# A change to a kernel

A Trainium2 kernel in raw Bass. Each change is traced through the code before it is run; then its result is given, and at the end why.

## The inputs

From the reference program:

~~~python
D_MODEL = 2048
BATCH = 1
SEQ = 512
DEPTH = 2
DEC_BATCH = 8
DEC_SEQ = 8
PAST_LEN = 1024
PAGE_SIZE = 128
N_A_LAYERS = DEPTH // 2
N_B_LAYERS = DEPTH - N_A_LAYERS
D_CONV = D_MODEL
CONV_WIDTH = 3
N_HEADS = 16
Q_LORA_RANK = 512
KV_LORA_RANK = 512
QK_NOPE_DIM = 128
QK_ROPE_DIM = 64
V_HEAD_DIM = 128
D_ATTN = N_HEADS * V_HEAD_DIM
SOFTMAX_SCALE = (QK_NOPE_DIM + QK_ROPE_DIM) ** -0.5
ROPE_THETA = 10000.0
RMS_EPS = 1e-6
Q_BLOCK = 128
kernel_name = "yoco_shortconv_mla_step"
_drawn_inputs = setup_inputs
def setup_inputs(seed: int = 0) -> dict:
    key = jax.random.key(seed)
    ks = jax.random.split(key, 26)
    f32 = jnp.float32
    n_pages = PAST_LEN // PAGE_SIZE
    n_used = DEC_BATCH * n_pages
    n_pool = n_used + max(1, n_used // 4)
    nrm = lambda k, shape, s: jax.random.normal(k, shape, f32) * s
    page_table = jax.random.permutation(ks[0], n_pool)[:n_used].reshape(DEC_BATCH, n_pages).astype(jnp.int32)
    return {
        'x_prompt': nrm(ks[1], (BATCH, SEQ, D_MODEL), 1.0),
        'x_sample': nrm(ks[2], (DEC_BATCH, DEC_SEQ, D_MODEL), 1.0),
        'state_conv': nrm(ks[3], (N_A_LAYERS, DEC_BATCH, CONV_WIDTH - 1, D_CONV), 1.0),
        'cache_ckv': nrm(ks[4], (n_pool, PAGE_SIZE, KV_LORA_RANK), 1.0),
        'cache_kpe': nrm(ks[5], (n_pool, PAGE_SIZE, QK_ROPE_DIM), 1.0),
        'page_table': page_table,
        'c_prompt': nrm(ks[6], (BATCH, D_MODEL), 1.0),
        'c_sample': nrm(ks[7], (DEC_BATCH, D_MODEL), 1.0),
        'w_ada': nrm(ks[8], (DEPTH, D_MODEL, 3 * D_MODEL), 0.5 * D_MODEL ** -0.5),
        'b_ada': nrm(ks[9], (DEPTH, 3 * D_MODEL), 0.02),
        'g_pre': 1.0 + nrm(ks[10], (DEPTH, D_MODEL), 0.02),
        'g_post': 1.0 + nrm(ks[11], (DEPTH, D_MODEL), 0.02),
        'conv_w_in': nrm(ks[12], (N_A_LAYERS, D_MODEL, 4 * D_CONV), D_MODEL ** -0.5),
        'conv_w': nrm(ks[13], (N_A_LAYERS, CONV_WIDTH, D_CONV), CONV_WIDTH ** -0.5),
        'conv_w_out': nrm(ks[14], (N_A_LAYERS, D_CONV, D_MODEL), D_CONV ** -0.5),
        'kv_g_in': 1.0 + nrm(ks[15], (D_MODEL,), 0.02),
        'kv_w_down': nrm(ks[16], (D_MODEL, KV_LORA_RANK + QK_ROPE_DIM), D_MODEL ** -0.5),
        'kv_g_latent': 1.0 + nrm(ks[17], (KV_LORA_RANK,), 0.02),
        'kv_w_up': nrm(ks[18], (KV_LORA_RANK, N_HEADS, QK_NOPE_DIM + V_HEAD_DIM), KV_LORA_RANK ** -0.5),
        'mla_w_in': nrm(ks[19], (N_B_LAYERS, D_MODEL, Q_LORA_RANK + D_ATTN), D_MODEL ** -0.5),
        'mla_g_q': 1.0 + nrm(ks[20], (N_B_LAYERS, Q_LORA_RANK), 0.02),
        'mla_w_uq': nrm(ks[21], (N_B_LAYERS, Q_LORA_RANK, N_HEADS * (QK_NOPE_DIM + QK_ROPE_DIM)), Q_LORA_RANK ** -0.5),
        'mla_w_out': nrm(ks[22], (N_B_LAYERS, D_ATTN, D_MODEL), D_ATTN ** -0.5),
    }
def setup_inputs(seed=0):
    import zlib
    import numpy as np
    out = dict(_drawn_inputs(seed))
    spreads = {}
    factors = {'g_post': 7.071, 'kv_g_in': 2.749, 'kv_g_latent': 2.977, 'mla_g_q': 8.0}
    for name, (base, spread) in spreads.items():
        noise = np.random.default_rng([zlib.crc32(name.encode()), seed]).standard_normal(out[name].shape)
        drawn = base * np.exp(spread * noise) if base else spread * noise
        out[name] = __import__('jax').numpy.asarray(drawn.astype(out[name].dtype))
    for name, factor in factors.items():
        out[name] = (out[name] * factor).astype(out[name].dtype)
    return out
~~~

## The kernel

This version passes the check below. Parts that the changes do not touch are left out, as marked.

~~~python
from contextlib import ExitStack
import numpy as np
import concourse.bass as bass
from concourse import mybir
F32 = mybir.dt.float32
F32R = mybir.dt.float32r
I32 = mybir.dt.int32
ALU = mybir.AluOpType
ACT = mybir.ActivationFunctionType
AX = mybir.AxisListType
P = 128
D = 2048
KT = D // P
TP = 512
NB, NS = 8, 8
TS = NB * NS
T = TP + TS
HALF = T // 2
H = 16
R = 512
CT = R // P
NOPE, ROPE, VD = 128, 64, 128
# ... lines 23 to 26 left out
SCALE = (NOPE + ROPE) ** -0.5
EPS = 1e-6
NEG = -1e30
# ... lines 30 to 42 stand in the diff
W_END = W_OUT + KT * 2
PGT = CT * P + PAGE
# ... lines 45 to 53 left out
class Chunk:
    def __init__(self, c, k=0, i=None):
        self.c, self.k, self.i = c, k, i
    def __add__(self, d):
        return Chunk(self.c + d, self.k, self.i)
    def at(self, d=0):
        return self.c + d if self.i is None else self.i * self.k + (self.c + d)
    @property
    def slot(self):
        return self.c % 2
    def turns(self):
        return self.c // 2 + 1 if self.i is None else self.i * (self.k // 2) + (self.c // 2 + 1)
def build(nc, wstream, adastream, x_in, small_in, cos_in, sin_in, pages, ptab, wk_in, wv_in,
          y_out, cst_out, ckv_out, kpe_out, x1_park):
    with ExitStack() as ctx:
# ... lines 69 to 72 left out
        def at(name, off, shape, dt=F32):
            n = int(np.prod(shape[1:]))
            assert off + n <= arena_floats, (name, off + n)
            return nc.alloc_sbuf_tensor_at(name, shape, dt, offset=base + 4 * off)
        def place(n):
            off = top[0]
            top[0] += (n + 7) // 8 * 8
            assert top[0] <= arena_floats, top[0]
            return off
        def sem(name):
            return ctx.enter_context(nc.semaphore(name))
        xo = place(KT * T)
        X = at("x_residual", xo, [P, KT * T])
# ... lines 86 to 89 left out
        QNH = at("q_latent_hi", xo + 4608, [P, CT * T], F32R)
# ... lines 91 to 104 stand in the diff
        QN = at("q_nope", po + 8192, [P, G, T])
        V = at("values", po + 10496, [P, QT, G * VD])
        QLAT = at("q_lat", po + 12544, [P, CT, NB, P])
# ... lines 108 to 115 left out
        ADA_RING = at("ada_ring", ao, [P, 4, CH])
        COS = at("cos", ao, [P, T])
        SIN = at("sin", ao + T, [P, T])
        WK = at("wk_ring", ao, [P, 2, CT * P])
        CKV = at("latent", ao + 2 * T, [P, CT * T])
        KPE = at("k_rope", ao + 2 * T + CT * T, [P, T])
        MOD = at("mod", place(96 * NM), [P, 96, NM])
        SM = at("small", place(SMALL), [P, SMALL])
        AT = at("mod_scale", place(KT * NM), [P, KT, NM])
        CST = at("conv_state", place(KT * 18), [P, KT * 18])
        PART = at("ada_part", place(AB), [P, AB])
        MX = at("row_stats", place(24), [P, 24])
        PTB = at("page_ids", place(NB * NPG), [1, NB * NPG], I32)
        R0 = at("rstd0", place(T), [P, T])
# ... lines 130 to 132 left out
        R1 = at("rstd1", uo, [P, T])
        to = place(3 * T)
        T1 = at("tmp1", to, [P, T])
        T2 = at("tmp2", to + T, [P, T])
# ... lines 137 to 139 left out
        RS = [R0, R1]
        TT = [T1, T2]
        PS = ctx.enter_context(nc.psum_tensor("ps", [P, 8, 512], F32))
        def small(name, lo=0, n=None):
            o, w = _C[name]
            return SM[:, o + lo:o + (w if n is None else lo + n)]
        ident = small("ident")
        def pair(p, rows=P):
            return PS[0:rows, 2 * p:2 * p + 2, 0:HALF]
        def halves(ap):
            return ap.rearrange("p (a n) -> p a n", a=2)
        def toks(ap):
            return ap.rearrange("p (b t) -> p b t", b=NB)
        raw_landed = [sem(f"raw_landed{i}") for i in range(2)]
# ... lines 154 to 160 stand in the diff
        var_ready, root_ready = sem("var_ready"), sem("root_ready")
        xsq_ready, xsq_used = [sem(f"xsq_ready{i}") for i in range(2)], [sem(f"xsq_used{i}") for i in range(2)]
# ... lines 163 to 169 stand in the diff
        h1_raw, h1_hi, h1_ready = sem("h1_raw"), sem("h1_hi"), sem("h1_ready")
        ckv_ready, kpe_ready = sem("ckv_ready"), sem("kpe_ready")
        qa_sq, qa_sq_used, qa_evac = ([sem(f"{k}{i}") for i in range(2)] for k in ("qa_sq", "qa_sq_used", "qa_evac"))
        z1_evac = [sem(f"z1_evac{i}") for i in range(2)]
        qn_raw, qn_hi, qn_ready = sem("qn_raw"), sem("qn_hi"), sem("qn_ready")
        rope_evac, qr_ready, ck_hi, ck_ready = sem("rope_evac"), sem("qr_ready"), sem("ck_hi"), sem("ck_ready")
# ... lines 176 to 181 left out
        sq_ready, sqk_done, new_done, new_evac = sem("sq_ready"), sem("sqk_done"), sem("new_done"), sem("new_evac")
        s_bias, s_exp, s_norm = sem("s_bias"), sem("s_exp"), sem("s_norm")
        str_done, spt_v, spt_a, spv_done, ols_ready, olt_done, olt_evac = (
            sem(n) for n in ("str_done", "spt_v", "spt_a", "spv_done", "ols_ready", "olt_done", "olt_evac"))
# ... lines 186 to 203 stand in the diff
            sp.dma_start(SM[:, :], small_in).then_inc(small_landed, 16)
            for q in range(4):
# ... lines 206 to 223 stand in the diff
                    q, j = k // 4, k % 4
# ... lines 225 to 233 stand in the diff
            sp.wait_ge(gate_done, KT)
            sp.dma_start(cst_out, CST[:, :]).then_inc(stored, 16)
            with sp.Fori(0, (W_KV - W_COUT) // 2) as i:
                for k in range(2):
                    load_w(Chunk(W_COUT + 2 + k, 2, i))
            for n in range(W_KV + 2, W_MLA + 2):
                load_w(Chunk(n))
                if n == W_KV + 3:
                    sp.wait_ge(x1_ready, KT)
                    sp.dma_start(x1_park, X[:, :]).then_inc(x_parked, 16)
            with sp.Fori(0, (W_ROPE - W_MLA) // 2) as i:
                for k in range(2):
                    load_w(Chunk(W_MLA + 2 + k, 2, i))
# ... lines 247 to 294 left out
            sp.wait_ge(olt_evac, NB)
            sp.dma_start(X[:, :], x1_park).then_inc(x1_back, 16)
            with sp.Fori(0, (W_END - W_OUT - 2) // 2) as i:
# ... lines 298 to 316 stand in the diff
                per = kts // split
                last = None
                for q in range(split):
# ... lines 320 to 333 left out
                    for kk in range(per):
                        k = q * per + kk
                        for a in range(2):
                            last = pe.matmul(PS[0:cols, 2 * p + a, 0:HALF], WL[:, c.slot, kk * cols:(kk + 1) * cols],
# ... lines 338 to 350 stand in the diff
                pe.wait_ge(ada_part, n)
                if before is not None:
                    pe.wait_ge(mod_done, before)
                for q in range(2):
                    last = pe.matmul(PS[:, bank, q * NM:(q + 1) * NM], PART[:, q * P:(q + 1) * P], small("sel"),
                                     start=True, stop=True)
                last.then_inc(ada_sel, 1)
# ... lines 358 to 364 left out
            def add_squares(ready, used, k, n):
                pe.wait_ge(ready[k % 2], k // 2 + 1)
                for a in range(2):
                    last = pe.matmul(PS[:, 6 + a, 0:HALF], small("ones"), TT[k % 2][:, a * HALF:(a + 1) * HALF],
                                     start=(k == 0), stop=(k == n - 1), skip_group_check=True)
                last.then_inc(used[k % 2] if k < n - 1 else stat_done, 1)
            pe.wait_ge(small_landed, 16)
# ... lines 372 to 395 stand in the diff
                        pe.wait_ge(s["evac"][j], i)
                        tile(Chunk(w0 + 2 * j, 4, i), j, ready=ready if j == 0 else None)
                column_sums(s["sq_used"], KT // 2)
            pe.wait_ge(z_ready, KT)
# ... lines 400 to 418 stand in the diff
                    tile(Chunk(W_MLA + 2 * j, 4, i), j, ready=h1_ready if j == 0 else None)
# ... lines 420 to 430 left out
                pe.wait_ge(z1_evac[j], H // 2)
# ... lines 432 to 439 stand in the diff
                        pe.wait_ge(w_lo_ready, n.at(1))
                    for k in range(CT):
# ... lines 442 to 448 stand in the diff
                                                     stop=(w is WL and k == CT - 1))
                last.then_inc(w_used, 1)
            pe.wait_ge(rope_evac, H // G)
# ... lines 452 to 620 left out
                    last.then_inc(so_done, 1)
# ... lines 622 to 632 stand in the diff
                act.activation(r[:, :], r[:, :], ACT.Sqrt).then_inc(root_ready, 1)
            act.wait_ge(small_landed, 16)
            act.activation(small("c"), small("c"), ACT.Silu).then_inc(silu_c, 1)
            for k in range(KT):
                if k % 4 == 0:
                    act.wait_ge(x_landed[k // 4], 16)
                if k >= 2:
# ... lines 640 to 647 stand in the diff
                for k in range(KT):
# ... lines 649 to 658 stand in the diff
                        act.wait_ge(u_done, m)
                        act.activation(halves(T1[:, :]), pair(0), ACT.Copy).then_inc(c_ready, 1)
# ... lines 661 to 665 left out
            def project_out(w0, s, ahead):
                def body(i, n, split):
                    for j in range(2):
# ... lines 669 to 675 left out
                        dst = B1[:, bass.ds(i * (2 * T) + j * T, T)]
# ... lines 677 to 684 left out
            for k in range(KT):
                act.wait_ge(x1_ready, k + 1)
# ... lines 687 to 702 stand in the diff
                act.activation(TT[t % 2][:, :], CKV[:, t * T:(t + 1) * T], ACT.Square).then_inc(kv_sq, 1)
# ... lines 704 to 798 left out
        def _(dve):
            steps = [0, None]
            def step(ins):
                ins.then_inc(dve_step, 1)
                steps[0] += 1
                if steps[1] is None:
                    dve.wait_ge(dve_step, steps[0])
                else:
                    i, per, first = steps[1]
                    dve.wait_ge(dve_step, (i - first) * per + steps[0] if first else i * per + steps[0])
            def copy(out, in_):
                return dve.tensor_scalar(out, in_, 1.0, None, ALU.mult)
            def loop(first, end, per, body):
                before = steps[0]
                with dve.Fori(first, end) as i:
                    steps[1] = (i, per, first)
                    body(i)
# ... lines 816 to 844 stand in the diff
                dve.wait_ge(hi_done, n)
                c = slice(k * T, (k + 1) * T)
# ... lines 847 to 874 stand in the diff
                dve.tensor_tensor(UP[:, 2:2 + HALF], PS[:, 2, 0:HALF], T1[:, 0:HALF], ALU.mult)
                dve.tensor_tensor(UP[:, 2 + HALF:2 + TP], PS[:, 3, 0:TP - HALF], T1[:, HALF:TP], ALU.mult)
                dve.tensor_tensor(US[:, :, 2:2 + NS], toks(PS[:, 3, TP - HALF:HALF]), toks(T1[:, TP:T]), ALU.mult).then_inc(u_done, 1)
# ... lines 878 to 881 left out
                for k in range(3):
# ... lines 883 to 886 left out
                    else:
                        dve.scalar_tensor_tensor(out=ACC[:, 0:TP], in0=UP[:, k:k + TP], scalar=w, in1=ACC[:, 0:TP],
# ... lines 889 to 951 stand in the diff
            rstd(4, R)
# ... lines 953 to 980 left out
            for k in range(CT):
                dve.wait_ge(ck_hi, k + 1)
                dve.tensor_tensor(CKL[:, k * TP:(k + 1) * TP], CKV[:, k * T:k * T + TP],
                                  CKH[:, k * TP:(k + 1) * TP].bitcast(F32), ALU.subtract).then_inc(ck_ready, 1)
# ... lines 985 to 992 stand in the diff
                    r, c = ROPE * (j % 2), (2 * g + j // 2) * TP
# ... lines 994 to 1087 left out
            def sample_gate(i):
                for s in range(2):
                    dve.wait_ge(so_done, i * 2 + (s + 1))
                    o = B1[:, bass.ds(i * (2 * T) + (s * T + TP), TS)]
                    o = o.rearrange("p (b t) -> p b t", b=NB)
                    mine = PS[:, 4 + s, 0:P].rearrange("p (b t) -> p b t", b=NB)[:, :, s * NS:(s + 1) * NS]
# ... lines 1094 to 1102 stand in the diff
    import concourse.bacc as bacc
    from concourse.bass_utils import run_bass_kernel_spmd
# ... lines 1105 to 1110 left out
    def tiles(a):
        return a.reshape(-1, P, a.shape[-1]).transpose(1, 0, 2).reshape(P, -1)
    def chunks(w, kts, cols):
# ... lines 1114 to 1119 stand in the diff
    nope = uq[:, :, :NOPE].reshape(R, -1)
# ... lines 1121 to 1124 left out
    v_chunks = chunks(up_v, 2, 512).reshape(H // G, 2, P, CH)
# ... lines 1126 to 1132 stand in the diff
    ada = np.concatenate([w_ada[0], w_ada[1]], axis=1)
# ... lines 1134 to 1147 left out
        np.eye(P, dtype=np.float32), np.ones((P, P), np.float32), sel, mask, mask8], axis=1)
# ... lines 1149 to 1159 left out
    ins = {"wstream": wstream, "adastream": adastream, "x_in": tiles(x), "small_in": small_in, "cos_in": cos_in,
           "sin_in": sin_in, "pages": pages, "ptab": page_table.reshape(1, -1).astype(np.int32), "wk_in": wk, "wv_in": wv}
# ... lines 1162 to 1178 left out
~~~

## The check

Each version is built for the chip and then run in the instruction-level simulator with its race detector on. The run must end, and the outputs must be finite and agree with the reference within bounds. A version can fail by a data race, a semaphore race, a deadlock, NaN or inf, wrong values, a read of memory that it has not written, or a refusal by the build. The simulator fills memory that was never written with NaN and refuses most reads of bytes that still belong to an earlier tile.

## Change 1, to the kernel above

~~~diff
--- before.py
+++ after.py
@@ -30,13 +30,16 @@
 G = 4
 QT = TP // P
 CH = 1024
+CH3 = 2 * 3 * P
 NM = NB + 1
 AB = 256
 ADA0 = 2 * D // AB
-W_CONV = 0
-W_COUT = W_CONV + 4 * KT * 2
+ON_POOL = range(2, KT, 3)
+W_THREE = KT // 2
+W_CONV = W_THREE + 2
+W_COUT = W_CONV + 8 * (KT - 1)
 W_KV = W_COUT + KT * 2
-W_MLA = W_KV + 2 * CT + 1
+W_MLA = W_KV + W_THREE + 2 + 1
 W_ROPE = W_MLA + 2 * (CT + H)
 W_GRP = W_ROPE + H // G
 W_OUT = W_GRP + 6 * (H // G)
@@ -91,14 +94,16 @@
         QNL = at("q_latent_lo", xo + 6912, [P, CT * T], F32R)
         OLS = at("sample_out_latent", xo, [P, R])
         CKN = at("new_latent", xo + 512, [NS, R])
-        B1 = at("tiles", place(KT * T), [P, KT * T])
+        bo = place(KT * T)
+        B1 = at("tiles", bo, [P, KT * T])
+        HX = at("h_ring", bo, [P, 4 * T])
+        ADA_FIRST = at("ada_first_ring", bo + KT * T - 4 * CH, [P, 4, CH])
         WR = at("w_raw", place(2 * CH), [P, 2, CH])
         WH = at("w_hi", place(2 * CH), [P, 2, CH], F32R)
         WL = at("w_lo", place(2 * CH), [P, 2, CH], F32R)
         po = place(2 * KT * T)
         OH = at("operand_hi", po, [P, KT * T], F32R)
         OL = at("operand_lo", po + KT * T, [P, KT * T], F32R)
-        ADA_FIRST = at("ada_first_ring", po, [P, 8, CH])
         CKH = at("latent_hi", po, [P, CT * TP], F32R)
         CKL = at("latent_lo", po + 2048, [P, CT * TP], F32R)
         QPA = at("q_rope_all", po + 4096, [P, (H // 2) * TP])
@@ -154,7 +159,7 @@
         w_hi_ready, w_lo_ready, w_used = sem("w_hi_ready"), sem("w_lo_ready"), sem("w_used")
         small_landed, x_landed = sem("small_landed"), [sem(f"x_landed{i}") for i in range(4)]
         rope_landed, ptab_landed = sem("rope_landed"), sem("ptab_landed")
-        ada0_landed = [sem(f"ada0_landed{i}") for i in range(8)]
+        ada0_landed = [sem(f"ada0_landed{i}") for i in range(4)]
         ada_landed = [sem(f"ada_landed{i}") for i in range(4)]
         ada_used, ada_part, ada_sel, mod_done = sem("ada_used"), sem("ada_part"), sem("ada_sel"), sem("mod_done")
         silu_c, stat_done = sem("silu_c"), sem("stat_done")
@@ -163,7 +168,7 @@
         h_raw, h_hi, h_ready = sem("h_raw"), sem("h_hi"), sem("h_ready")
         c_ready, u_done, z_ready, gate_done = sem("c_ready"), sem("u_done"), sem("z_ready"), sem("gate_done")
         y_hi, y_ready = sem("y_hi"), sem("y_ready")
-        co = {k: [sem(f"co_{k}{i}") for i in range(2)] for k in ("sq", "sq_used", "evac")}
+        co = {k: [sem(f"co_{k}{i}") for i in range(2)] for k in ("sq", "sq_used", "evac", "scaled")}
         x1_ready, x1sq, x1sq_used = sem("x1_ready"), [sem(f"x1sq{i}") for i in range(2)], [sem(f"x1sq_used{i}") for i in range(2)]
         xg_hi, xg_ready, x_parked = sem("xg_hi"), sem("xg_ready"), sem("x_parked")
         kv_evac, kv_sq, kv_sq_used = sem("kv_evac"), sem("kv_sq"), sem("kv_sq_used")
@@ -186,18 +191,20 @@
         wv_landed = [sem(f"wv_landed{i}") for i in range(2)]
         so_done, so_evac = sem("so_done"), sem("so_evac")
         o_hi, o_ready = sem("o_hi"), sem("o_ready")
-        wo = {k: [sem(f"wo_{k}{i}") for i in range(2)] for k in ("sq", "sq_used", "evac")}
-        x1_back, yout_ready = sem("x1_back"), sem("yout_ready")
+        wo = {k: [sem(f"wo_{k}{i}") for i in range(2)] for k in ("sq", "sq_used", "evac", "scaled")}
+        x1_back, out_rstd = sem("x1_back"), sem("out_rstd")
+        normed, normed_pool = sem("normed"), sem("normed_pool")
+        yout_ready, yout_pool = sem("yout_ready"), sem("yout_pool")
         dve_step = sem("dve_step")
         stored = sem("stored")
         block = ctx.enter_context(nc.Block())
         @block.sync
         def _(sp):
-            def load_w(n):
+            def load_w(n, width=CH):
                 if n.i is not None or n.c >= 2:
                     sp.wait_ge(w_lo_ready, n.at(-1))
-                src = wstream[bass.ds(n.at(), 1), :, :].rearrange("a p n -> p (a n)")
-                sp.dma_start(WR[:, n.slot, :], src).then_inc(raw_landed[n.slot], 16)
+                src = wstream[bass.ds(n.at(), 1), :, 0:width].rearrange("a p n -> p (a n)")
+                sp.dma_start(WR[:, n.slot, 0:width], src).then_inc(raw_landed[n.slot], 16)
             def load_ada(blk, j, dst, landed):
                 src = adastream[bass.ds(blk, 1), bass.ds(j, 1), :, :].rearrange("a b p n -> p (a b n)")
                 sp.dma_start(dst, src).then_inc(landed, 16)
@@ -206,18 +213,26 @@
                 w = KT * T // 4
                 sp.dma_start(X[:, q * w:(q + 1) * w], x_in[:, q * w:(q + 1) * w]).then_inc(x_landed[q], 16)
             sp.dma_start(PTB[:, :], ptab).then_inc(ptab_landed, 16)
-            load_w(Chunk(0))
-            load_w(Chunk(1))
-            for q in range(2):
-                for j in range(4):
-                    load_ada(q, j, ADA_FIRST[:, 4 * q + j, :], ada0_landed[4 * q + j])
-            with sp.Fori(1, ADA0 // 2) as i:
-                for q in range(2):
+            load_w(Chunk(0), CH3)
+            load_w(Chunk(1), CH3)
+            for i in range(ADA0 // 2):
+                for q, (dst, landed) in enumerate(((ADA_FIRST, ada0_landed), (ADA_RING, ada_landed))):
                     for j in range(4):
-                        sp.wait_ge(ada_used, i * 8 + (4 * q + j + 1 - 8))
-                        load_ada(i * 2 + q, j, ADA_FIRST[:, 4 * q + j, :], ada0_landed[4 * q + j])
+                        if i:
+                            sp.wait_ge(ada_used, i * 8 + (4 * q + j + 1 - 8))
+                        load_ada(i + q * (ADA0 // 2), j, dst[:, j, :], landed[j])
+                if i:
+                    load_w(Chunk(i + 1), CH3 if i + 1 < W_THREE else CH)
             for j in range(4):
+                sp.wait_ge(ada_used, 4 * (ADA0 - 1) + j + 1)
                 load_ada(ADA0, j, ADA_RING[:, j, :], ada_landed[j])
+            load_w(Chunk(W_CONV - 1))
+            for k in range(8):
+                if k in (2, 5):
+                    load_w(Chunk(W_CONV + k // 3))
+                q, j = k // 4, k % 4
+                sp.wait_ge(ada_used, 4 * ADA0 + 4 * q + j + 1)
+                load_ada(ADA0 + 1 + q, j, ADA_RING[:, j, :], ada_landed[j])
             def conv_loads(m, n, last):
                 for k in range(8):
                     load_w(n + k)
@@ -225,9 +240,9 @@
                     if q == 0 or not last:
                         sp.wait_ge(ada_used, m * 8 + (4 * ADA0 + 4 * q + j + 1))
                         load_ada(m * 2 + (ADA0 + 1 + q), j, ADA_RING[:, j, :], ada_landed[j])
-            with sp.Fori(0, KT - 1) as m:
-                conv_loads(m, Chunk(2, 8, m), False)
-            conv_loads(KT - 1, Chunk(2 + 8 * (KT - 1)), True)
+            with sp.Fori(1, KT - 1) as m:
+                conv_loads(m, Chunk(W_CONV - 8 + 2, 8, m), False)
+            conv_loads(KT - 1, Chunk(W_COUT - 8 + 2), True)
             sp.wait_ge(ada_used, 4 * 48)
             sp.dma_start(COS[:, :], cos_in).then_inc(rope_landed, 16)
             sp.dma_start(SIN[:, :], sin_in).then_inc(rope_landed, 16)
@@ -298,19 +313,41 @@
                 for k in range(2):
                     load_w(Chunk(W_OUT + 2 + k, 2, i))
             for kt in range(KT):
-                sp.wait_ge(yout_ready, kt + 1)
+                pooled = len([t for t in ON_POOL if t <= kt])
+                if kt in ON_POOL:
+                    sp.wait_ge(yout_pool, pooled)
+                else:
+                    sp.wait_ge(yout_ready, kt + 1 - pooled)
                 sp.dma_start(y_out[:, kt * T:(kt + 1) * T], X[:, kt * T:(kt + 1) * T]).then_inc(stored, 16)
             sp.wait_ge(stored, 16 * (3 + KT))
         @block.gpsimd
         def _(pool):
-            def rest(n):
+            def rest(n, width=CH):
                 pool.wait_ge(w_hi_ready, n.at(1))
-                pool.tensor_tensor(WL[:, n.slot, :], WR[:, n.slot, :], WH[:, n.slot, :].bitcast(F32),
+                pool.tensor_tensor(WL[:, n.slot, 0:width], WR[:, n.slot, 0:width], WH[:, n.slot, 0:width].bitcast(F32),
                                    ALU.subtract).then_inc(w_lo_ready, 1)
-            with pool.Fori(0, W_END // 2) as i:
+            with pool.Fori(0, W_THREE // 2) as i:
+                rest(Chunk(0, 2, i), CH3)
+                rest(Chunk(1, 2, i), CH3)
+            with pool.Fori(W_THREE // 2, W_END // 2) as i:
                 rest(Chunk(0, 2, i))
                 rest(Chunk(1, 2, i))
             rest(Chunk(W_END - 1))
+            pool.wait_ge(x1_back, 16)
+            pool.wait_ge(wo["scaled"][0], KT // 2)
+            pool.wait_ge(wo["scaled"][1], KT // 2)
+            pool.wait_ge(out_rstd, 1)
+            tiles = list(ON_POOL)
+            def add(n):
+                c = slice(tiles[n] * T, (tiles[n] + 1) * T)
+                pool.wait_ge(normed_pool, n + 1)
+                pool.tensor_tensor(X[:, c], X[:, c], B1[:, c], ALU.add).then_inc(yout_pool, 1)
+            for n, t in enumerate(tiles):
+                c = slice(t * T, (t + 1) * T)
+                pool.tensor_tensor(B1[:, c], B1[:, c], R1[:, :], ALU.mult).then_inc(normed_pool, 1)
+                if n:
+                    add(n - 1)
+            add(len(tiles) - 1)
         @block.tensor
         def _(pe):
             def tile(n, p, ready=None, each=None, hi=OH, lo=OL, kts=KT, cols=P, split=2):
@@ -338,13 +375,30 @@
                                              hi[:, k * T + a * HALF:k * T + (a + 1) * HALF],
                                              start=False, stop=(k == kts - 1))
                     last.then_inc(w_used, 1)
-            def ada_block(ring, slots, landed, turns, bank):
+            def three_tiles(n, i, ready, each=None):
+                for w in (WH, WL):
+                    pe.wait_ge(w_hi_ready if w is WH else w_lo_ready, n.at(1))
+                    for kk in range(2):
+                        k = 2 * i + kk
+                        if w is WH:
+                            if each:
+                                each(k)
+                            pe.wait_ge(ready, k + 1)
+                        for t in range(3):
+                            for a in range(2):
+                                for x in (OH, OL) if w is WH else (OH,):
+                                    last = pe.matmul(PS[:, 2 * t + a, 0:HALF], w[:, n.slot, (3 * kk + t) * P:(3 * kk + t + 1) * P],
+                                                     x[:, k * T + a * HALF:k * T + (a + 1) * HALF],
+                                                     start=(w is WH and k == 0 and x is OH),
+                                                     stop=(w is WL and k == KT - 1))
+                last.then_inc(w_used, 1)
+            def ada_block(ring, landed, turns, bank):
                 for j in range(4):
                     pe.wait_ge(landed[j], turns * 16)
                     for g in range(4):
                         k = 4 * j + g
                         last = pe.matmul(PS[32 * g:32 * g + 32, bank, 0:AB], small("c", 32 * k, 32),
-                                         ring[:, slots + j, g * AB:(g + 1) * AB],
+                                         ring[:, j, g * AB:(g + 1) * AB],
                                          start=(j == 0), stop=(j == 3), skip_group_check=True)
                     last.then_inc(ada_used, 1)
             def ada_select(n, bank, before):
@@ -372,24 +426,35 @@
             for k in range(KT):
                 add_squares(xsq_ready, xsq_used, k, KT)
             pe.wait_ge(silu_c, 1)
-            with pe.Fori(0, ADA0 // 2) as i:
+            pe.wait_ge(var_ready, 1)
+            for i in range(ADA0 // 2):
                 for q in range(2):
-                    ada_block(ADA_FIRST, 4 * q, ada0_landed[4 * q:4 * q + 4], i + 1, 4 + q)
-                    ada_select(i * 2 + (q + 1), 2 + q, i * 2 + q)
-            with pe.Fori(0, KT) as m:
-                n = Chunk(W_CONV, 8, m)
+                    b = 2 * i + q
+                    ada_block(*((ADA_FIRST, ada0_landed), (ADA_RING, ada_landed))[q], i + 1, 6)
+                    ada_select(b + 1, 7, b if b else None)
+                if i:
+                    three_tiles(Chunk(i - 1), i - 1, h_ready)
+            three_tiles(Chunk(W_THREE - 1), W_THREE - 1, h_ready)
+            ada_block(ADA_RING, ada_landed, ADA0 // 2 + 1, 6)
+            ada_select(ADA0 + 1, 7, ADA0)
+            pe.wait_ge(u_done, 1)
+            tile(Chunk(W_THREE), 1)
+            ada_block(ADA_RING, ada_landed, ADA0 // 2 + 2, 6)
+            ada_select(ADA0 + 2, 7, ADA0 + 1)
+            with pe.Fori(1, KT) as m:
+                n = Chunk(W_CONV - 8, 8, m)
                 pe.wait_ge(z_ready, m)
-                tile(n, 0, ready=h_ready)
-                ada_block(ADA_RING, 0, ada_landed, m * 2 + 1, 4)
+                tile(n, 0)
+                ada_block(ADA_RING, ada_landed, m * 2 + (ADA0 // 2 + 1), 6)
                 pe.wait_ge(gate_done, m)
                 tile(n + 2, 1)
-                ada_select(m * 2 + (ADA0 + 1), 5, m * 2 + ADA0)
+                ada_select(m * 2 + (ADA0 + 1), 7, m * 2 + ADA0)
                 pe.wait_ge(c_ready, m + 1)
                 tile(n + 4, 0)
-                ada_block(ADA_RING, 0, ada_landed, m * 2 + 2, 4)
+                ada_block(ADA_RING, ada_landed, m * 2 + (ADA0 // 2 + 2), 6)
                 pe.wait_ge(u_done, m + 1)
                 tile(n + 6, 1)
-                ada_select(m * 2 + (ADA0 + 2), 5, m * 2 + (ADA0 + 1))
+                ada_select(m * 2 + (ADA0 + 2), 7, m * 2 + (ADA0 + 1))
             def project_out(w0, ready, s):
                 with pe.Fori(0, KT // 2) as i:
                     for j in range(2):
@@ -400,19 +465,15 @@
             pe.wait_ge(gate_done, KT)
             project_out(W_COUT, y_ready, co)
             pe.wait_ge(var_ready, 2)
-            for t in range(CT):
-                if t >= 2:
-                    pe.wait_ge(kv_evac, t - 1)
-                else:
-                    pe.wait_ge(co["evac"][t], KT // 2)
-                if t == 0:
-                    tile(Chunk(W_KV), 0, ready=xg_ready, each=lambda k: add_squares(x1sq, x1sq_used, k, KT))
-                else:
-                    tile(Chunk(W_KV + 2 * t), t % 2)
-            pe.wait_ge(kv_evac, CT - 1)
-            tile(Chunk(W_KV + 2 * CT), 0, cols=ROPE, split=1)
+            for j in range(2):
+                pe.wait_ge(co["evac"][j], KT // 2)
+            for i in range(W_THREE):
+                three_tiles(Chunk(W_KV + i), i, xg_ready, each=lambda k: add_squares(x1sq, x1sq_used, k, KT))
+            pe.wait_ge(var_ready, 3)
+            tile(Chunk(W_KV + W_THREE), 3)
+            pe.wait_ge(kv_evac, 3)
+            tile(Chunk(W_KV + W_THREE + 2), 2, cols=ROPE, split=1)
             column_sums([kv_sq_used], CT)
-            pe.wait_ge(kv_evac, CT + 1)
             with pe.Fori(0, CT // 2) as i:
                 for j in range(2):
                     pe.wait_ge(qa_evac[j], i)
@@ -432,8 +493,8 @@
             pe.wait_ge(qn_ready, CT)
             for g in range(H // G):
                 n = Chunk(W_ROPE + g)
-                if g:
-                    pe.wait_ge(rope_evac, g)
+                if g >= 2:
+                    pe.wait_ge(rope_evac, g - 1)
                 pe.wait_ge(w_hi_ready, n.at(1))
                 for w in (WH, WL):
                     if w is WL:
@@ -442,7 +503,7 @@
                         for p in range(2):
                             for a in range(2):
                                 for x in (QNH, QNL) if w is WH else (QNH,):
-                                    last = pe.matmul(PS[:, 2 * p + a, 0:HALF],
+                                    last = pe.matmul(PS[:, 4 * (g % 2) + 2 * p + a, 0:HALF],
                                                      w[:, n.slot, k * 256 + p * P:k * 256 + (p + 1) * P],
                                                      x[:, k * T + a * HALF:k * T + (a + 1) * HALF],
                                                      start=(w is WH and k == 0 and x is QNH),
@@ -622,11 +683,11 @@
             project_out(W_OUT, o_ready, wo)
         @block.scalar
         def _(act):
-            def round_w(n):
+            def round_w(n, width=CH):
                 if n.i is not None or n.c >= 2:
                     act.wait_ge(w_used, n.at(-1))
                 act.wait_ge(raw_landed[n.slot], n.turns() * 16)
-                act.activation(WH[:, n.slot, :], WR[:, n.slot, :], ACT.Copy).then_inc(w_hi_ready, 1)
+                act.activation(WH[:, n.slot, 0:width], WR[:, n.slot, 0:width], ACT.Copy).then_inc(w_hi_ready, 1)
             def root(k, rows=T):
                 act.wait_ge(var_ready, k)
                 r = RS[(k - 1) % 2]
@@ -640,8 +701,6 @@
                     act.wait_ge(xsq_used[k % 2], k // 2)
                 act.activation(TT[k % 2][:, :], X[:, k * T:(k + 1) * T], ACT.Square).then_inc(xsq_ready[k % 2], 1)
             root(1)
-            round_w(Chunk(0))
-            round_w(Chunk(1))
             def round_tiles(raw, hi_done, free=None):
                 if free is not None:
                     act.wait_ge(w_used, free)
@@ -649,10 +708,19 @@
                     if raw is not None:
                         act.wait_ge(raw, k + 1)
                     act.activation(OH[:, k * T:(k + 1) * T], B1[:, k * T:(k + 1) * T], ACT.Copy).then_inc(hi_done, 1)
-            act.wait_ge(ada_used, 4 * ADA0)
-            round_tiles(h_raw, h_hi)
-            with act.Fori(0, KT) as m:
-                n = Chunk(W_CONV + 2, 8, m)
+            for i in range(W_THREE):
+                round_w(Chunk(i), CH3)
+                for k in (2 * i, 2 * i + 1):
+                    act.wait_ge(h_raw, k + 1)
+                    act.activation(OH[:, k * T:(k + 1) * T], HX[:, k % 4 * T:(k % 4 + 1) * T], ACT.Copy).then_inc(h_hi, 1)
+            round_w(Chunk(W_CONV - 2))
+            round_w(Chunk(W_CONV - 1))
+            act.activation(halves(T1[:, :]), pair(0), ACT.Copy).then_inc(c_ready, 1)
+            act.activation(halves(T2[:, :]), pair(2), ACT.Silu).then_inc(z_ready, 1)
+            round_w(Chunk(W_CONV))
+            round_w(Chunk(W_CONV + 1))
+            with act.Fori(1, KT) as m:
+                n = Chunk(W_CONV - 8 + 2, 8, m)
                 for k in range(8):
                     round_w(n + k)
                     if k == 1:
@@ -687,16 +755,13 @@
                 if k >= 2:
                     act.wait_ge(x1sq_used[k % 2], k // 2)
                 act.activation(TT[k % 2][:, :], X[:, k * T:(k + 1) * T], ACT.Square).then_inc(x1sq[k % 2], 1)
-                xg = B1[:, k * T:(k + 1) * T]
-                act.activation(xg, X[:, k * T:(k + 1) * T], ACT.Copy, scale=small("gin", k, 1)).then_inc(xg_hi, 1)
-                act.wait_ge(xg_hi, 2 * k + 1)
-                act.activation(OH[:, k * T:(k + 1) * T], xg, ACT.Copy).then_inc(xg_hi, 1)
-            round_w(Chunk(W_KV + 2))
+                act.activation(OH[:, k * T:(k + 1) * T], X[:, k * T:(k + 1) * T], ACT.Copy, scale=small("gin", k, 1)).then_inc(xg_hi, 1)
+                if k % 2 and k >= 3:
+                    round_w(Chunk(W_KV + k // 2 + 1))
             root(3)
             for t in range(CT):
-                if t:
-                    round_w(Chunk(W_KV + 2 * t + 2))
-                round_w(Chunk(W_KV + 2 * t + 3))
+                if t < 3:
+                    round_w(Chunk(W_KV + W_THREE + 1 + t))
                 act.wait_ge(kv_evac, t + 1)
                 if t >= 2:
                     act.wait_ge(kv_sq_used, t - 1)
@@ -816,29 +881,34 @@
                     assert steps[0] == before + per, (steps[0] - before, per)
                     steps[1] = None
                 steps[0] = before + per * (end - first)
-            def rstd(k, n):
+            def rstd(k, n, done=None):
                 r = RS[(k - 1) % 2]
                 dve.wait_ge(stat_done, k)
                 dve.tensor_scalar(halves(r[:, :]), PS[:, 6:8, 0:HALF], 1.0 / n, EPS, ALU.mult, ALU.add).then_inc(var_ready, 1)
                 dve.wait_ge(root_ready, k)
-                step(dve.reciprocal(r[:, :], r[:, :]))
+                if done is None:
+                    step(dve.reciprocal(r[:, :], r[:, :]))
+                else:
+                    dve.reciprocal(r[:, :], r[:, :]).then_inc(done, 1)
+                    dve.wait_ge(done, 1)
             def mod_part(n, bank, before):
                 dve.wait_ge(ada_used, n * 4)
-                dve.wait_ge(ada_sel, before)
+                if before is not None:
+                    dve.wait_ge(ada_sel, before)
                 dve.tensor_copy(PART[:, :], PS[:, bank, 0:AB]).then_inc(ada_part, 1)
             def mod_bias(n, bank, blk):
                 dve.wait_ge(ada_sel, n)
                 o = _C["bada"][0]
                 dve.tensor_tensor(MOD[:, bass.ds(blk * 2, 2), :], PS[:, bank, 0:2 * NM].rearrange("p (a n) -> p a n", a=2),
                                   SM[:, bass.ds(blk * 2 + o, 2)].unsqueeze(2).broadcast_to([P, 2, NM]), ALU.add).then_inc(mod_done, 1)
-            def scale_table(src, g, one):
-                gb = g.unsqueeze(2).broadcast_to([P, KT, NM])
-                step(dve.scalar_tensor_tensor(out=AT[:, :, :], in0=MOD[:, src:src + KT, :], scalar=one, in1=gb,
+            def scale_table(src, gain, one, k0=0, n=KT):
+                gb = small(*gain, n).unsqueeze(2).broadcast_to([P, n, NM])
+                step(dve.scalar_tensor_tensor(out=AT[:, k0:k0 + n, :], in0=MOD[:, src:src + n, :], scalar=one, in1=gb,
                                               op0=ALU.add, op1=ALU.mult))
-            def modulate(k, shift, raw):
-                t = B1[:, k * T:k * T + TP]
+            def modulate(tile, k, shift, raw):
+                t = tile[:, 0:TP]
                 dve.tensor_scalar(t, t, AT[:, k, 0:1], MOD[:, shift + k, 0:1], ALU.mult, ALU.add)
-                s = toks(B1[:, k * T + TP:(k + 1) * T])
+                s = toks(tile[:, TP:T])
                 step(dve.tensor_tensor(s, s, AT[:, k, 1:NM].unsqueeze(2).broadcast_to([P, NB, NS]), ALU.mult))
                 dve.tensor_tensor(s, s, MOD[:, shift + k, 1:NM].unsqueeze(2).broadcast_to([P, NB, NS]), ALU.add).then_inc(raw, 1)
             def rest(k, hi_done, n, ready):
@@ -847,28 +917,31 @@
                 dve.tensor_tensor(OL[:, c], B1[:, c], OH[:, c].bitcast(F32), ALU.subtract).then_inc(ready, 1)
             rstd(1, D)
             dve.wait_ge(small_landed, 16)
-            def first_mod(i):
-                for q in range(2):
-                    mod_part(i * 2 + (q + 1), 4 + q, i * 2 + q)
-                    mod_bias(i * 2 + (q + 1), 2 + q, i * 2 + q)
-                c = bass.ds(i * (2 * T), 2 * T)
-                dve.tensor_tensor(B1[:, c].rearrange("p (a n) -> p a n", a=2), X[:, c].rearrange("p (a n) -> p a n", a=2),
-                                  R0[:, :].unsqueeze(1).broadcast_to([P, 2, T]), ALU.mult)
             for q in range(4):
                 dve.wait_ge(x_landed[q], 16)
-            loop(0, ADA0 // 2, 0, first_mod)
-            dve.wait_ge(mod_done, ADA0)
-            scale_table(KT, small("gpre", 0, KT), 1.0)
-            for k in range(KT):
-                modulate(k, 0, h_raw)
-                if k:
-                    rest(k - 1, h_hi, k, h_ready)
-            rest(KT - 1, h_hi, KT, h_ready)
+            for i in range(ADA0 // 2):
+                for q in range(2):
+                    b = 2 * i + q
+                    mod_part(b + 1, 6, b if b else None)
+                    mod_bias(b + 1, 7, i + q * (ADA0 // 2))
+                dve.wait_ge(mod_done, 2 * i + 2)
+                scale_table(KT + 2 * i, ("gpre", 2 * i), 1.0, 2 * i, 2)
+                for k in (2 * i, 2 * i + 1):
+                    h = HX[:, k % 4 * T:(k % 4 + 1) * T]
+                    if k >= 4:
+                        dve.wait_ge(h_hi, k - 3)
+                    step(dve.tensor_tensor(h, X[:, k * T:(k + 1) * T], R0[:, :], ALU.mult))
+                    modulate(h, k, 0, h_raw)
+                for k in (2 * i, 2 * i + 1):
+                    c = slice(k * T, (k + 1) * T)
+                    dve.wait_ge(h_hi, k + 1)
+                    dve.tensor_tensor(OL[:, c], HX[:, k % 4 * T:(k % 4 + 1) * T], OH[:, c].bitcast(F32),
+                                      ALU.subtract).then_inc(h_ready, 1)
             step(dve.memset(UP[:, 0:2], 0.0))
             def conv(m):
                 a = m * 2 + ADA0
-                mod_part(m * 2 + (ADA0 + 1), 4, a)
-                dve.wait_ge(w_used, m * 8 + 4)
+                mod_part(m * 2 + (ADA0 + 1), 6, a)
+                dve.wait_ge(w_used, m * 8 + (W_CONV - 4))
                 dve.wait_ge(c_ready, m + 1)
                 so = _C["state"][0]
                 copy(US[:, :, 0:2], SM[:, bass.ds(m * (2 * NB) + so, 2 * NB)].rearrange("p (b t) -> p b t", b=NB))
@@ -889,63 +962,84 @@
                                                  op0=ALU.mult, op1=ALU.add)
                         step(dve.scalar_tensor_tensor(out=cs, in0=US[:, :, k:k + NS], scalar=w, in1=cs,
                                                       op0=ALU.mult, op1=ALU.add))
-                mod_bias(m * 2 + (ADA0 + 1), 5, a)
-                mod_part(m * 2 + (ADA0 + 2), 4, m * 2 + (ADA0 + 1))
-                dve.wait_ge(w_used, m * 8 + 8)
+                mod_bias(m * 2 + (ADA0 + 1), 7, a)
+                mod_part(m * 2 + (ADA0 + 2), 6, m * 2 + (ADA0 + 1))
+                dve.wait_ge(w_used, m * 8 + W_CONV)
                 step(dve.tensor_tensor(halves(ACC[:, :]), pair(1), halves(ACC[:, :]), ALU.mult))
                 dve.wait_ge(z_ready, m + 1)
                 dve.tensor_tensor(B1[:, bass.ds(m * T, T)], ACC[:, :], T2[:, :], ALU.mult).then_inc(gate_done, 1)
-                mod_bias(m * 2 + (ADA0 + 2), 5, m * 2 + (ADA0 + 1))
+                mod_bias(m * 2 + (ADA0 + 2), 7, m * 2 + (ADA0 + 1))
             loop(0, KT, 4, conv)
             dve.wait_ge(gate_done, KT)
-            def project_out(hi_done, ready, s):
+            def project_out(hi_done, ready, s, layer):
                 for t in range(KT):
                     rest(t, hi_done, t + 1, ready)
+                scale_table(48 * layer + 2 * KT, ("gpost", KT * layer), 0.0)
                 step(dve.memset(ACC[:, :], 0.0))
                 def squares(i):
                     for j in range(2):
                         dve.wait_ge(s["sq"][j], i + 1)
                         dve.tensor_tensor(ACC[:, :], ACC[:, :], TT[j][:, :], ALU.add).then_inc(s["sq_used"][j], 1)
+                        dve.wait_ge(s["evac"][j], i + 1)
+                        p = B1[:, bass.ds(i * (2 * T) + j * T, TP)]
+                        dve.tensor_scalar(p, p, AT[:, bass.ds(i * 2 + j, 1), 0:1].rearrange("p a n -> p (a n)"), None, ALU.mult)
+                        b = toks(B1[:, bass.ds(i * (2 * T) + (j * T + TP), TS)])
+                        a = AT[:, bass.ds(i * 2 + j, 1), 1:NM].rearrange("p a n -> p (a n)").unsqueeze(2)
+                        dve.tensor_tensor(b, b, a.broadcast_to([P, NB, NS]), ALU.mult).then_inc(s["scaled"][j], 1)
                         dve.wait_ge(s["sq_used"][j], i + 1)
                 loop(0, KT // 2, 0, squares)
-            project_out(y_hi, y_ready, co)
-            def residual(k, layer, ready, end):
-                rstd(k, D)
-                scale_table(48 * layer + 2 * KT, small("gpost", KT * layer, KT), 0.0)
+            project_out(y_hi, y_ready, co, 0)
+            def residual(r, which, s, before, ready, end=None):
                 for j in range(2):
-                    dve.wait_ge((co if layer == 0 else wo)["evac"][j], KT // 2)
-                r = RS[(k - 1) % 2]
-                for t in range(KT):
-                    b = B1[:, t * T:(t + 1) * T]
-                    step(dve.tensor_tensor(b, b, r[:, :], ALU.mult))
-                    xs, bs = toks(X[:, t * T + TP:(t + 1) * T]), toks(B1[:, t * T + TP:(t + 1) * T])
-                    dve.scalar_tensor_tensor(out=X[:, t * T:t * T + TP], in0=B1[:, t * T:t * T + TP], scalar=AT[:, t, 0:1],
-                                             in1=X[:, t * T:t * T + TP], op0=ALU.mult, op1=ALU.add)
-                    step(dve.tensor_tensor(bs, bs, AT[:, t, 1:NM].unsqueeze(2).broadcast_to([P, NB, NS]), ALU.mult))
-                    dve.tensor_tensor(xs, xs, bs, ALU.add).then_inc(ready, 1)
+                    dve.wait_ge(s["scaled"][j], KT // 2)
+                def add(n):
+                    c = slice(which[n] * T, (which[n] + 1) * T)
+                    dve.wait_ge(normed, before + n + 1)
+                    dve.tensor_tensor(X[:, c], X[:, c], B1[:, c], ALU.add).then_inc(ready, 1)
                     if end:
-                        end(t)
+                        end(n)
+                for n, t in enumerate(which):
+                    c = slice(t * T, (t + 1) * T)
+                    dve.tensor_tensor(B1[:, c], B1[:, c], r[:, :], ALU.mult).then_inc(normed, 1)
+                    if n:
+                        add(n - 1)
+                add(len(which) - 1)
             def rest_xg(t):
                 if t:
-                    rest(t - 1, xg_hi, 2 * t, xg_ready)
-            residual(2, 0, x1_ready, rest_xg)
-            rest(KT - 1, xg_hi, 2 * KT, xg_ready)
+                    c = slice((t - 1) * T, t * T)
+                    dve.wait_ge(xg_hi, t)
+                    dve.scalar_tensor_tensor(out=OL[:, c], in0=X[:, c], scalar=small("gin", t - 1, 1), in1=OH[:, c].bitcast(F32),
+                                             op0=ALU.mult, op1=ALU.subtract).then_inc(xg_ready, 1)
+            rstd(2, D)
+            residual(R1, range(KT), co, 0, x1_ready, rest_xg)
+            rest_xg(KT)
+            scale_table(48 + KT, ("gpre", KT), 1.0)
             step(dve.memset(ACC[:, :], 0.0))
             rstd(3, D)
-            scale_table(48 + KT, small("gpre", KT, KT), 1.0)
-            for t in range(CT):
-                dve.wait_ge(w_used, W_KV + 2 * t + 2)
-                dve.tensor_tensor(halves(CKV[:, t * T:(t + 1) * T]), pair(t % 2), halves(R0[:, :]), ALU.mult).then_inc(kv_evac, 1)
-                for k in range(4 * t, 4 * t + 4):
-                    c = slice(k * T, (k + 1) * T)
-                    step(dve.tensor_tensor(B1[:, c], X[:, c], R0[:, :], ALU.mult))
-                    modulate(k, 48, h1_raw)
+            def latent(t):
+                p = 3 if t == 3 else t
+                dve.tensor_tensor(halves(CKV[:, t * T:(t + 1) * T]), pair(p), halves(R0[:, :]), ALU.mult).then_inc(kv_evac, 1)
+            def latent_square(t):
                 dve.wait_ge(kv_sq, t + 1)
                 dve.tensor_tensor(ACC[:, :], ACC[:, :], TT[t % 2][:, :], ALU.add).then_inc(kv_sq_used, 1)
                 dve.wait_ge(kv_sq_used, t + 1)
+            dve.wait_ge(w_used, W_KV + W_THREE)
+            for t in range(3):
+                latent(t)
+            for k in range(KT):
+                c = slice(k * T, (k + 1) * T)
+                step(dve.tensor_tensor(B1[:, c], X[:, c], R0[:, :], ALU.mult))
+                modulate(B1[:, c], k, 48, h1_raw)
+                if k < 3:
+                    latent_square(k)
+                if k == 6:
+                    dve.wait_ge(w_used, W_KV + W_THREE + 2)
+                    latent(3)
+                if k == 8:
+                    latent_square(3)
             dve.wait_ge(w_used, W_MLA)
             dve.wait_ge(rope_landed, 32)
-            dve.tensor_tensor(halves(KPE[0:ROPE, :]), pair(0, ROPE), halves(R0[0:ROPE, :]), ALU.mult).then_inc(kv_evac, 1)
+            dve.tensor_tensor(halves(KPE[0:ROPE, :]), pair(2, ROPE), halves(R0[0:ROPE, :]), ALU.mult).then_inc(kv_evac, 1)
             dve.wait_ge(kv_evac, CT + 1)
             for k in range(KT):
                 rest(k, h1_hi, k + 1, h1_ready)
@@ -985,8 +1079,8 @@
             for g in range(H // G):
                 dve.wait_ge(w_used, W_ROPE + g + 1)
                 for dst, p, tab in ((T1, 0, COS), (T2, 1, SIN), (ACC, 1, COS)):
-                    dve.tensor_tensor(halves(dst[:, :]), pair(p), halves(tab[:, :]), ALU.mult)
-                dve.tensor_tensor(halves(R1[:, :]), pair(0), halves(SIN[:, :]), ALU.mult).then_inc(rope_evac, 1)
+                    dve.tensor_tensor(halves(dst[:, :]), pair(2 * (g % 2) + p), halves(tab[:, :]), ALU.mult)
+                dve.tensor_tensor(halves(R1[:, :]), pair(2 * (g % 2)), halves(SIN[:, :]), ALU.mult).then_inc(rope_evac, 1)
                 dve.wait_ge(rope_evac, g + 1)
                 for j in range(G):
                     s = slice(RH * j, RH * j + RH)
@@ -1094,9 +1188,10 @@
                     dve.tensor_tensor(o, mine, o, ALU.mult).then_inc(so_evac, 1)
             loop(0, H // 2, 0, sample_gate)
             dve.wait_ge(so_evac, H)
-            project_out(o_hi, o_ready, wo)
+            project_out(o_hi, o_ready, wo, 1)
+            rstd(6, D, out_rstd)
             dve.wait_ge(x1_back, 16)
-            residual(6, 1, yout_ready, None)
+            residual(R1, [t for t in range(KT) if t not in ON_POOL], wo, KT, yout_ready)
 def kernel(x_prompt, x_sample, state_conv, cache_ckv, cache_kpe, page_table, c_prompt, c_sample,
            w_ada, b_ada, g_pre, g_post, conv_w_in, conv_w, conv_w_out,
            kv_g_in, kv_w_down, kv_g_latent, kv_w_up, mla_w_in, mla_g_q, mla_w_uq, mla_w_out):
@@ -1114,6 +1209,9 @@
         k, n = w.shape
         a = w.reshape(k // (kts * P), kts, P, n // cols, cols).transpose(3, 0, 2, 1, 4)
         return a.reshape(-1, P, kts * cols)
+    def three(w):
+        a = chunks(w, 2, 3 * P)
+        return np.concatenate([a, np.zeros(a.shape[:2] + (CH - CH3,), a.dtype)], axis=2)
     x = np.concatenate([x_prompt[0].T, x_sample.reshape(TS, D).T], axis=1)
     w_in = conv_w_in[0].reshape(D, 4, KT, P)[:, [1, 2, 3, 0]].transpose(0, 2, 1, 3).reshape(D, -1)
     uq = mla_w_uq[0].reshape(R, H, NOPE + ROPE)
@@ -1126,7 +1224,8 @@
     q_chunks = chunks(nope, CT, 256).reshape(H // G, 2, P, CH)
     groups = np.concatenate([q_chunks, k_chunks, v_chunks], axis=1).reshape(-1, P, CH)
     wstream = np.concatenate([
-        chunks(w_in, 8, P), chunks(conv_w_out[0], 8, P), chunks(kv_w_down[:, :R], 8, P),
+        three(w_in[:, :3 * P]), chunks(w_in[:, 3 * P:], 8, P), chunks(conv_w_out[0], 8, P),
+        three(kv_w_down[:, :3 * P]), chunks(kv_w_down[:, 3 * P:R], 8, P),
         chunks(kv_w_down[:, R:], KT, ROPE), chunks(mla_w_in[0], 8, P), chunks(rope, CT, 256), groups,
         chunks(mla_w_out[0], 8, P)])
     assert wstream.shape[0] == W_END
~~~

### Trace

1. Hunks in order.
 - Constants: W_THREE=8, W_CONV=10, W_COUT=130, W_KV=162, W_MLA=173, W_ROPE=213, W_GRP=217, W_OUT=241, W_END=273.
 - Buffers: HX (4T) and a 4-slot ADA_FIRST move into B1.
 - Semaphores: four `ada0_landed`, plus `scaled`, `out_rstd`, `normed`, `normed_pool`, `yout_pool`.
 - sync: width argument, unrolled ada/weight loads, conv loop from m=1, output stores split.
 - gpsimd: narrow residuals, then a share of the last residual add.
 - tensor: `three_tiles` on banks 0-5, ada on banks 6 and 7, KV through `three_tiles`, rope in alternating bank groups.
 - scalar: rounding merged with the h tiles and the x1 tiles.
 - vector: modulation per pair, `scaled`, new `residual`, `rest_xg`, KV evacuation.
 - host: `three()` packing.

2. Does the stream length match? `three(w_in[:, :3*P])` gives 8 chunks. The other 7808 columns give 61·2=122, so W_COUT=130 holds. KV is 8+2+1=11, so W_MLA=173 holds. `rest` covers 0..271 and then 272. W_MLA and W_OUT stay odd, so the slot parity in later loops is unchanged.

3. Where do HX and ADA_FIRST sit? HX covers floats 0..2303 of B1 and ADA_FIRST covers 5120..9215, which are disjoint. For k≥4, HX slot k%4 is rewritten after `dve.wait_ge(h_hi, k - 3)`, so the scalar read of tile k-4 has ended. The vector read of k-4 was issued earlier, and the vector engine's own `dve.wait_ge(mod_done, 2 * i + 2)`, on a later vector instruction's increment, covers it. `conv(0)` writes B1 tile 0 after `h_hi` 16 was waited for. No overlap.

4. Ada ring, by hand. Block b=2i+q waits for `ada_used` ≥ 8i+4q+j-7, which is block b-2's part j. Block 16 waits 61+j (block 15). Blocks 17 and 18 wait 65+j and 69+j. Turns on ADA_RING are 1..8, then 9 and 10, then 11 at m=1 (`m * 2 + 9`). They match.

5. Banks 6 and 7 in the first phase: the variance read is closed by `pe.wait_ge(var_ready, 1)`. The next `ada_block` follows `ada_select`, which waits for `ada_part`; the select's bank 7 is guarded by `mod_done`. `three_tiles` keeps one start per bank, at k==0 with OH, so partial sums survive the interleaving.

6. Scale table: blk i fills MOD 2i, 2i+1 and blk i+8 fills MOD 16+2i. `scale_table(KT + 2 * i, ("gpre", 2 * i), 1.0, 2 * i, 2)` reads exactly those after `mod_done` 2i+2. Written before read.

7. Could the scalar engine read pair(0) and pair(2) too early? `round_w(Chunk(9))` first waits `w_used` ≥ 8, the end of all eight triple chunks. The vector wait at m=0 is only `w_used` ≥ 6, but `c_ready` ≥ 1 comes after that 8. Closed. For m=1, tile chunks 10 and 11 start after `z_ready` 1. Rounding chunk 13 waits `w_used` 12, so the pair(0) read stands behind its matmuls.

8. Early loads: chunk i+1 is loaded in trip i≥1 and waits `w_lo_ready` ≥ i. That needs chunk i-1 rounded, which needs `w_used` ≥ i-2, given by the PE in trip i-2. There is no cycle. Chunk 9 waits 8, chunk 10 waits 9 and chunk 11 waits 10, all reachable before block 17 ends. conv loads run 12..123 and then 124..131.

9. Now the KV phase on the sync queue. The C-out loop loads 132..163, so W_KV+1=163 is the last. The unchanged code follows: `for n in range(W_KV + 2, W_MLA + 2): load_w(Chunk(n))`, and `if n == W_KV + 3: sp.wait_ge(x1_ready, KT)`. Chunks 164 and 165 are issued, and then sync stops until `x1_ready` is 16. Chunk 166 is behind that wait.

10. Who needs chunk 166 before `x1_ready` reaches 16? In the scalar loop over k, `if k % 2 and k >= 3: round_w(Chunk(W_KV + k // 2 + 1))` rounds 164 at k=3, 165 at k=5 and 166 at k=7. The old code rounded only W_KV+2, and only after this loop.
 - k=3 waits `w_used` 163: the PE needs `xg_ready` 2, given by `rest_xg(2)`. Met.
 - k=5 waits `w_used` 164: it needs `xg_ready` 4, given by `rest_xg(4)`, which needs `xg_hi` 4. Met.
 - k=7 writes OH (`xg_hi` becomes 8), then calls `round_w(Chunk(166))`. Slot 0, turns 166//2+1=84, so it waits `raw_landed[0]` ≥ 1344. The slot 0 loads so far are 0, 2, ..., 164, which is 83, giving 1328. It waits for sync.

11. Can the vector engine still reach `x1_ready` 16 without the scalar engine? `add(n)` increments `ready` and then calls `end(n)`, which is `rest_xg(n)` with `dve.wait_ge(xg_hi, t)`. `add(8)` gives `x1_ready` 9 and its `rest_xg(8)` waits 8, met. `add(9)` gives `x1_ready` 10 and then `rest_xg(9)` waits `xg_hi` ≥ 9. The ninth increment is the k=8 activation, behind the stuck `round_w(166)`. So `x1_ready` stays at 10.

12. The circle: sync waits `x1_ready` 16 (stands at 10), scalar waits `raw_landed[0]` 1344 (at 1328), vector waits `xg_hi` 9 (at 8). The PE can finish triple chunk 165 and then lacks `w_hi_ready` for 166; gpsimd lacks the same. Only sync issues loads into WR, only scalar raises `xg_hi`, and only vector raises `x1_ready`. No timing breaks it.

13. Other places, briefly. `scaled` follows waits on both `sq` and `evac`, so B1 is not scaled under the scalar copy that fills it. In the last residual, normed counts from before=KT=16, matching the first residual's 16 increments; the pool tiles 2, 5, 8, 11, 14 are disjoint from the vector's. gpsimd touches only SBUF. Rope groups 0 and 1 use banks 0-3 and 4-7, and g≥2 waits `rope_evac` g-1; the waits before group 1 touch banks freed in lines left out. The ada bank 7 read of the last `mod_bias` precedes `y_ready` on the vector queue, ahead of the sums in banks 6-7. The project_out scalar lines are left out; their loads and rounds through W_KV+1 are implied by the passing code's next explicit round at W_KV+2.

14. Weighing: nothing before the KV phase shows a race or a bad value. The circle of step 12 is certain on every schedule and is met before any output of the latent path. The forecast is that the kernel stops, with sync, scalar and vector waiting on each other.

Verdict before the run: it deadlocks (chance of passing: 3 in 100).

### Result

The version deadlocked.

~~~text
DeadlockException: Deadlock detected!
simulate(): machine quiescent with 19 timeline(s) still parked — deadlock:
  core 0 I-1604: parked on SemWait { wait: SyncWait { sync_type: semaphore, id: 102, ant_name: Some("w_hi_ready"), wait_mode: sem_ge_reg, wait_value: None, wait_reg: Some("Pool_tmp_1601") }, receive_overhead_ns: 35 }
  core 0 I-3461: parked on SemWait { wait: SyncWait { sync_type: semaphore, id: 102, ant_name: Some("w_hi_ready"), wait_mode: sem_ge_imm, wait_value: Some(167), wait_reg: None }, receive_overhead_ns: 12 }
  core 0 I-482: parked on SemWait { wait: SyncWait { sync_type: semaphore, id: 149, ant_name: Some("x1_ready"), wait_mode: sem_ge_imm, wait_value: Some(16), wait_reg: None }, receive_overhead_ns: 0 }
  core 0 I-5872: parked on SemWait { wait: SyncWait { sync_type: semaphore, id: 100, ant_name: Some("raw_landed0"), wait_mode: sem_ge_imm, wait_value: Some(1344), wait_reg: None }, receive_overhead_ns: 8 }
  core 0 I-6998: parked on SemWait { wait: SyncWait { sync_type: semaphore, id: 154, ant_name: Some("xg_hi"), wait_mode: sem_ge_imm, wait_value: Some(9), wait_reg: None }, receive_overhead_ns: 7 }
[cut]
~~~

## Trying a fix

Step 12's circle is the fault: the printed part of the cut message shows `x1_ready` 16, `raw_landed0` 1344 and `xg_hi` 9, with two waits on `w_hi_ready`. The park must stand behind every load that the x1 loop rounds, through chunk W_KV + 8.

~~~diff
--- before.py
+++ after.py
@@ -254,5 +254,5 @@
             for n in range(W_KV + 2, W_MLA + 2):
                 load_w(Chunk(n))
-                if n == W_KV + 3:
+                if n == W_KV + W_THREE:
                     sp.wait_ge(x1_ready, KT)
                     sp.dma_start(x1_park, X[:, :]).then_inc(x_parked, 16)
~~~

Chunk 170 is now issued before the wait; its load needs `w_lo_ready` 169, so chunk 168, which scalar rounds at k=11. `x1_ready` 16 needs only `xg_hi` 14, and k=13 follows that round, so no circle remains. X is only read meanwhile. The KV evacuation, the rope banks and the split last residual now run for the first time; left-out waits on banks 4 to 7 are the main risk, which looks moderate. Chance of passing: 82 in 100.

The patched version passed the check.

The pass confirms that moving the park removes the circle and that no second fault stood behind it in the check; the patched version was not run on a chip. The patch cures the fault and keeps the whole change; the park copy gives up its place ahead of five loads. The cause's "must stand behind every load that the x1 loop rounds" is false: a place behind chunk 168 suffices, since `x1_ready` 16 precedes any need for 169. The try's "X is only read meanwhile" rests on left-out lines: `QNH`, `QNL`, `OLS` and `CKN` lie on bytes of X, and no printed line waits on `x_parked`; the check reported no race there.

## Why change 1 failed

The rule comes from the code: a wait on an in-order queue holds back every load behind it, so no load there may be needed to reach the awaited count. The kernel before the change held the same sync line safely: its x1 loop over k rounded nothing, and the first KV tile used chunks 160 and 161, loaded before the wait. A chip would hang too (not run): the Trainium skill's "Debugging Trainium Hangs" lists unsatisfiable semaphore waits as a cause.

The trace in hindsight. The forecast of a deadlock was right, by the real cause; steps 9 to 12 decided it. The message prints only awaited values; the counts reached come from the code.

Step 10 is false where it says the old code "rounded only W_KV+2, and only after this loop": it rounded W_KV+2 straight after the loop and W_KV+3 to W_KV+9 after `root(3)`.

Step 13 rested partly on left-out lines, for the banks before rope group 1 and the project_out rounds. The patched version, which changes only the place of the wait and of the park copy after it, settles those doubts for the check.

To carry over. When a change puts waits for loads into a producer chain, or moves a wait on that chain's end within the queue of the loads, list each load standing behind a wait on that chain's end, and compare the highest chunk the chain needs to reach that end with the last one loaded before that wait.
